# A change to a kernel

A Trainium2 kernel in raw Bass. Each change is traced through the code before it is run; then its result is given, and at the end why.

## The inputs

From the reference program:

~~~python
D_MODEL = 1024
BATCH = 1
SEQ = 256
DEPTH = 4
N_MIXERS = 3
SB_HEADS = 16
SB_HEAD_DIM = D_MODEL // SB_HEADS
SB_BLOCK = 128
SSD_EXPAND = 2
SSD_D_INNER = SSD_EXPAND * D_MODEL
SSD_HEAD_DIM = 64
SSD_HEADS = SSD_D_INNER // SSD_HEAD_DIM
SSD_GROUPS = 8
SSD_HPG = SSD_HEADS // SSD_GROUPS
SSD_STATE = 128
SSD_CONV = 4
SSD_CHUNK = 128
SSD_CONV_DIM = SSD_D_INNER + 2 * SSD_GROUPS * SSD_STATE
SSD_IN_DIM = SSD_D_INNER + SSD_CONV_DIM + SSD_HEADS
SSD_NORM_GROUP = SSD_D_INNER // SSD_GROUPS
SC_WIDTH = 3
D_FF = 2816
RMS_EPS = 1e-6
N_SB_LAYERS = (DEPTH + 2) // 3
N_SSD_LAYERS = (DEPTH + 1) // 3
N_SC_LAYERS = DEPTH // 3
kernel_name = "hybrid_sb_ssd_shortconv_macaron"
_drawn_inputs = setup_inputs
def setup_inputs(seed: int = 0) -> dict:
    key = jax.random.key(seed)
    ks = jax.random.split(key, 24)
    f32 = jnp.float32
    def wn(k, shape, fan_in):
        return jax.random.normal(k, shape, f32) * (fan_in ** -0.5)
    def gain(k, shape):
        return 1.0 + 0.01 * jax.random.normal(k, shape, f32)
    dt0 = jnp.exp(jax.random.uniform(ks[14], (N_SSD_LAYERS, SSD_HEADS), f32)
                  * (np.log(0.1) - np.log(0.001)) + np.log(0.001))
    dt_bias = dt0 + jnp.log(-jnp.expm1(-dt0))
    return {
        "x": jax.random.normal(ks[0], (BATCH, SEQ, D_MODEL), f32),
        "ffn1_norm": gain(ks[1], (DEPTH, D_MODEL)),
        "ffn1_w_gu": wn(ks[2], (DEPTH, D_MODEL, 2 * D_FF), D_MODEL),
        "ffn1_w_down": wn(ks[3], (DEPTH, D_FF, D_MODEL), D_FF),
        "mix_norm": gain(ks[4], (DEPTH, D_MODEL)),
        "ffn2_norm": gain(ks[5], (DEPTH, D_MODEL)),
        "ffn2_w_gu": wn(ks[6], (DEPTH, D_MODEL, 2 * D_FF), D_MODEL),
        "ffn2_w_down": wn(ks[7], (DEPTH, D_FF, D_MODEL), D_FF),
        "sb_w_qkv": wn(ks[8], (N_SB_LAYERS, D_MODEL, 3 * D_MODEL), D_MODEL),
        "sb_w_o": wn(ks[9], (N_SB_LAYERS, D_MODEL, D_MODEL), D_MODEL),
        "ssd_w_in": wn(ks[10], (N_SSD_LAYERS, D_MODEL, SSD_IN_DIM), D_MODEL),
        "ssd_conv_w": wn(ks[11], (N_SSD_LAYERS, SSD_CONV, SSD_CONV_DIM), SSD_CONV),
        "ssd_conv_b": 0.01 * jax.random.normal(ks[12], (N_SSD_LAYERS, SSD_CONV_DIM), f32),
        "ssd_dt_bias": dt_bias,
        "ssd_a_log": jnp.log(jax.random.uniform(ks[15], (N_SSD_LAYERS, SSD_HEADS), f32, 1.0, 16.0)),
        "ssd_d": gain(ks[16], (N_SSD_LAYERS, SSD_HEADS)),
        "ssd_norm": gain(ks[17], (N_SSD_LAYERS, SSD_D_INNER)),
        "ssd_w_out": wn(ks[18], (N_SSD_LAYERS, SSD_D_INNER, D_MODEL), SSD_D_INNER),
        "sc_w_in": wn(ks[19], (N_SC_LAYERS, D_MODEL, 3 * D_MODEL), D_MODEL),
        "sc_conv_w": wn(ks[20], (N_SC_LAYERS, SC_WIDTH, D_MODEL), SC_WIDTH),
        "sc_w_out": wn(ks[21], (N_SC_LAYERS, D_MODEL, D_MODEL), D_MODEL),
        "final_norm": gain(ks[22], (D_MODEL,)),
    }
def setup_inputs(seed=0):
    import zlib
    import numpy as np
    out = dict(_drawn_inputs(seed))
    spreads = {}
    factors = {'ffn1_norm': 5.483,
     'mix_norm': 2.973,
     'ffn2_norm': 7.427,
     'ssd_conv_b': 26.811,
     'ssd_d': 64.0,
     'ssd_norm': 56.256,
     'final_norm': 31.819}
    for name, (base, spread) in spreads.items():
        noise = np.random.default_rng([zlib.crc32(name.encode()), seed]).standard_normal(out[name].shape)
        drawn = base * np.exp(spread * noise) if base else spread * noise
        out[name] = __import__('jax').numpy.asarray(drawn.astype(out[name].dtype))
    for name, factor in factors.items():
        out[name] = (out[name] * factor).astype(out[name].dtype)
    return out
~~~

## The kernel

This version passes the check below. Parts that the changes do not touch are left out, as marked.

~~~python
from contextlib import ExitStack
import concourse.bass as bass
from concourse import mybir
F32 = mybir.dt.float32
F32R = mybir.dt.float32r
ACT = mybir.ActivationFunctionType
ALU = mybir.AluOpType
P = 128
SEQ, D, DFF = 256, 1024, 2816
HALVES = SEQ // P
KD = D // P
NB = D // 512
QUARTERS = NB * HALVES
EPS = 1e-6
HEADS, HEAD_DIM = 16, 64
# ... lines 16 to 28 left out
def unit_col(u):
    return sum(256 if kind == "H" else 512 for kind in UNITS[:u])
def down_parts(u):
    return 1 if UNITS[u] == "H" else 2
def ffn_order():
    order, turned, waiting = [], {}, []
    for u, kind in enumerate(UNITS):
        own = {"P": ("G0", "G1", "U0", "U1"), "H": ("H0", "H1"),
               "S": ("B11", "A1", "B22", "A3", "B21", "A2", "A4")}[kind]
        own = [(u, name) for name in own]
        lead, head = {"P": (1, 2), "H": (1, 2), "S": (2, 3)}[kind]
# ... lines 40 to 45 left out
        if kind == "S" and UNITS[u - 1] == "H":
# ... lines 47 to 54 left out
    return order + waiting + [(u, f"D{j}") for j in range(down_parts(u))], turned
FFN_ORDER, TURNED_AFTER = ffn_order()
N_UNITS, N_SUMS = len(UNITS), UNITS.count("S")
HOME = {"A1": "B11", "A2": "B11", "A3": "B12", "A4": "B21"}
# ... lines 59 to 66 stand in the diff
          ("ffn", 3, 0), ("attention", 3, 1), ("ffn", 3, 1)]
BLOCKS = {"ffn": len(FFN_ORDER), "attention": 4 + 8 + 4, "ssd": 1 + 8 + 16 + 8, "conv": 16 + 4}
def build_trunk(nc, x, ffn1_norm, ffn1_w_gu, ffn1_w_down, mix_norm, ffn2_norm, ffn2_w_gu,
                ffn2_w_down, sb_w_qkv, sb_w_o, ssd_w_in, ssd_conv_w, ssd_conv_b, ssd_dt_bias,
                ssd_a_log, ssd_d, ssd_norm, ssd_w_out, sc_w_in, sc_conv_w, sc_w_out, final_norm,
                out):
    base, total = [], 0
    for kind, _, _ in PHASES:
        base.append(total)
        total += BLOCKS[kind]
    base.append(total)
# ... lines 78 to 83 left out
        return before(p, attention=1, ssd=1, conv=1)
    def raw_base(p):
        return before(p, ssd=3 * SSD_G, conv=2 * KD)
    def chan_base(p):
        return before(p, ssd=4 * SSD_G, conv=KD)
    def tap_base(p):
        return before(p, ssd=3 * 4 * SSD_G, conv=SC_W * KD)
# ... lines 91 to 93 left out
        return before(p, conv=KD)
    def mt_base(p):
        return before(p, attention=KD, ssd=SSD_G, conv=KD)
    def mtp_base(p):
        return before(p, attention=KD, ssd=SSD_G)
# ... lines 99 to 141 left out
    def block_columns(n):
        p = max(q for q in range(n_phases) if base[q] <= n)
        kind, i = PHASES[p][0], n - base[p]
# ... lines 145 to 154 left out
    def place(p, i, name, n_dmas):
        n = base[p] + i
# ... lines 157 to 160 left out
        if name in LAST_USE:
            last_op = base[p] + FFN_ORDER.index((FFN_ORDER[i][0], LAST_USE[name]))
# ... lines 163 to 166 left out
    for p, (kind, _, index) in enumerate(PHASES):
        for i in range(BLOCKS[kind]):
            n = base[p] + i
# ... lines 170 to 186 left out
    with ctx:
        ctx.enter_context(nc.allow_non_contiguous_dma(reason="parameter rows"))
        def sb(name, shape, dt=F32):
            return ctx.enter_context(nc.sbuf_tensor(name, shape, dt))
        def sem(name):
            return ctx.enter_context(nc.semaphore(name))
# ... lines 193 to 201 left out
        N_REST = SSD_INNER // P + SSD_CONV_DIM // P + SC_W * KD
        par = sb("par", [P, N_NORM + N_TAP + N_REST])
        ident = sb("ident", [P, P])
        ones = sb("ones", [P, P])
# ... lines 206 to 212 stand in the diff
        rstd = sb("rstd", [P, 2])
        half_rstd = sb("half_rstd", [P, 2])
        rstd_diag = sb("rstd_diag", [P, HALVES, P])
        rstd_row = sb("rstd_row", [P, SEQ])
# ... lines 217 to 244 left out
        z_soft = area(2 * 384).rearrange("p (b c) -> p b c", b=2)
        softplus = area(2 * 384).rearrange("p (b c) -> p b c", b=2)
        att = area(2 * 384).rearrange("p (b c) -> p b c", b=2)
# ... lines 248 to 268 left out
        dt_bias_bc = sb("dt_bias_bc", [P, SSD_HEADS])
        a_log_bc = sb("a_log_bc", [P, SSD_HEADS])
        d_bc = sb("d_bc", [P, SSD_HEADS])
        dts = sb("dts", [P, 9, CH])
# ... lines 273 to 278 stand in the diff
        dta_lo = sb("dta_lo", [P, CH], F32R)
        upper_r = sb("upper_r", [P, P], F32R)
        acum_t = sb("acum_t", [CH, P])
# ... lines 282 to 286 left out
        bank = [ctx.enter_context(nc.psum_tensor(f"bank{i}", [P, 512], F32)) for i in range(8)]
        up = bank[4:6]
        tb = bank[6:8]
        z_bank = bank[4:7]
# ... lines 291 to 304 left out
        const_zero = sem("const_zero")
        const_done = sem("const_done")
# ... lines 307 to 345 left out
        dt_copied, dt_turned = sem("dt_copied"), sem("dt_turned")
        xd_done = sem("xd_done")
        z_silu = sem("z_silu")
# ... lines 349 to 355 stand in the diff
        dt_act, dt_dve = sem("dt_act"), sem("dt_dve")
        cum2_ps, seg_done, decay_done = sem("cum2_ps"), sem("seg_done"), sem("decay_done")
        acum_t_done, seg_out = sem("acum_t_done"), sem("seg_out")
# ... lines 359 to 372 left out
        def acc_wait(eng, p, i):
            kind = PHASES[p][0]
            if i == 3:
                eng.wait_ge(block_used, base[p + 1])
            elif kind == "ffn":
                eng.wait_ge(acc_ready, before(p, ffn=3, attention=2, ssd=2, conv=2) + i + 1)
            elif i == 1:
                eng.wait_ge(block_used, base[p + 1] - 1)
# ... lines 381 to 402 left out
        def _(sp):
# ... lines 404 to 415 left out
            def load(m):
                p, i, name, _, slot, freed = loads[m]
                kind, layer, index = PHASES[p]
                if freed is not None:
                    sp.wait_ge(lo_done, freed + 1)
                    if slot >= SSD_STAGE_SLOTS and freed < base[after_ssd - 1] <= base[p]:
# ... lines 422 to 453 left out
            sp.dma_start(final_gain, final_norm.rearrange("(a d) -> a d", a=1).to_broadcast([P, D])).then_inc(gain_in, 16)
# ... lines 455 to 461 left out
        def _(pool):
            pool.memset(ident[:, :], 0.0).then_inc(const_zero, 1)
            pool.wait_ge(const_zero, 1)
            pool.affine_select(out=ident[:, :], in_=ident[:, :], compare_op=ALU.not_equal, fill=1.0,
                               base=0, pattern=[[-1, P]], channel_multiplier=1).then_inc(const_done, 1)
            pool.memset(neg_half[:, :], -0.5).then_inc(const_zero, 1)
            pool.memset(ones[:, :], 1.0).then_inc(const_zero, 1)
# ... lines 469 to 483 stand in the diff
            pool.dma_start(a_log_bc[:, :], ssd_a_log.to_broadcast([P, SSD_HEADS])).then_inc(bc_in, 16)
            pool.dma_start(d_bc[:, :], ssd_d.to_broadcast([P, SSD_HEADS])).then_inc(bc_in, 16)
            def root(mean, t, result, step_sem, first, done, scale):
                pool.tensor_scalar(t[:, 2:4], mean, scale, EPS, ALU.mult, ALU.add).then_inc(step_sem, 1)
                pool.wait_ge(step_sem, first)
                pool.tensor_tensor(result, t[:, 2:4], neg_half[:, :], ALU.pow).then_inc(done, 1)
            def phase_rstd(p):
                pool.wait_ge(sq_done, QUARTERS * (p + 1))
                pool.tensor_tensor(ms[:, 0:2], ss[:, 0:2], ss[:, 2:4], ALU.add).then_inc(rms_step, 1)
# ... lines 493 to 497 left out
                if PHASES[p][0] == "ffn":
                    pool.tensor_scalar(half_rstd[:, :], rstd[:, :], 0.5, None, ALU.mult).then_inc(half_done, 1)
# ... lines 500 to 502 left out
                for h in range(HALVES):
                    pool.tensor_scalar(rstd_diag[:, h, :], ident[:, :], rstd[:, h:h + 1], None,
                                       ALU.mult).then_inc(diag_done, 1)
# ... lines 506 to 513 left out
            def weight_sums(p):
                _, layer, index = PHASES[p]
                w_gu = (ffn1_w_gu, ffn2_w_gu)[index][layer]
                for u in range(N_UNITS):
# ... lines 518 to 522 left out
                    pool.dma_start(stage[other][:, :].rearrange("p (k c) -> p k c", k=4), b22,
                                   accum_op=ALU.add).then_inc(a3_in, 16)
                    pool.wait_ge(lo_done, base[p] + FFN_ORDER.index((u, "A1")) + 1)
                    pool.dma_start(stage[to][:, :].rearrange("p (k c) -> p k c", k=4), b22,
                                   accum_op=ALU.add).then_inc(a2_in, 16)
            for p in range(n_phases + 1):
# ... lines 529 to 531 left out
                if p < n_phases and PHASES[p][0] == "ssd":
# ... lines 533 to 539 left out
                    for q in range(4):
                        if q >= 1:
                            pool.wait_ge(block_used, base[p] + 4 + q)
                        rows_ = seg_rows[16 * q:16 * (q + 1), :].rearrange("(a h) l -> a (h l)", a=1)
                        pool.dma_start(decay[:, q // 2, 4 * (q % 2):4 * (q % 2 + 1), :, :].rearrange("p g r l -> p (g r l)"),
                                       rows_.to_broadcast([P, 16 * P])).then_inc(seg_in[q], 16)
                    for g in range(SSD_G):
# ... lines 547 to 550 left out
                        for c in range(2):
                            d = decay[:, c, g, :, :]
                            pool.tensor_tensor(d, d, cb[:, c:c + 1, :].to_broadcast([P, SSD_HPG, P]),
                                               ALU.mult).then_inc(wdec_done, 1)
                    y_root(SSD_G - 1)
        @block.scalar
        def _(act):
            def split(n):
                if n >= total:
                    return
                s, q, c = slot_of[n], n % SPLIT_SLOTS, block_columns(n)
                p = max(r for r in range(n_phases) if base[r] <= n)
                u, name = FFN_ORDER[n - base[p]] if PHASES[p][0] == "ffn" else (0, None)
                sums = sums_before(nth("ffn", p), u)
                if name in SUM_STEP:
                    act.wait_ge(w_summed, len(SUM_STEP) * sums + SUM_STEP[name])
                elif name == "A2":
                    act.wait_ge(a2_in, 16 * (sums + 1))
                elif name == "A3":
                    act.wait_ge(a3_in, 16 * (sums + 1))
                else:
                    act.wait_ge(stage_in[s], loaded[n])
                if n >= SPLIT_SLOTS:
                    act.wait_ge(block_used, n - SPLIT_SLOTS + 1)
                act.activation(w_hi[q][:, 0:c], stage[s][:, 0:c], ACT.Copy).then_inc(hi_done, 1)
# ... lines 576 to 611 left out
            def ffn(p):
                f, b0 = nth("ffn", p), base[p]
# ... lines 614 to 639 left out
                def released(u, name, i):
                    if name == "G1":
                        silu(u, i, 512, lambda h: bank[4 + h][:, :])
                    elif name == "H1":
                        silu(u, i, 256, lambda h: bank[4 + h][:, 0:256])
                    elif name == "B11":
                        part(p1, bank[4], i)
                    elif name == "A1":
                        part(p5, bank[5], i)
                    elif name == "A2":
# ... lines 650 to 653 left out
                def released_by_sums(u, name):
# ... lines 655 to 657 left out
                    elif name == "A4" and u == N_UNITS - 1:
# ... lines 659 to 670 left out
            def attention(p):
                a = nth("attention", p)
                b0 = base[p]
# ... lines 674 to 690 left out
                def attend(h):
                    act.wait_ge(log_att_done, HEADS * a + h + 1)
                    act.activation(att[:, h % 2, :], att[:, h % 2, :], ACT.Exp).then_inc(att_done, 1)
# ... lines 694 to 697 left out
                for j in range(4):
                    split(b0 + 8 + 2 * j)
                    for m in range(HEADS_PER_J):
                        h = HEADS_PER_J * j + m
                        H = HEADS * a + h
                        if h >= 5 and h % 2:
                            o_hi((h - 5) // 2)
                        act.wait_ge(z_ps, H + 1)
                        act.activation(z_soft[:, h % 2, :], z_bank[h % 3][:, 0:384], ACT.Abs).then_inc(abs_done, 1)
                        act.wait_ge(abs_done, H + 1)
                        act.activation(z_soft[:, h % 2, :], z_soft[:, h % 2, :], ACT.Exp, scale=-1.0).then_inc(exp_done, 1)
                        act.wait_ge(exp_done, H + 1)
# ... lines 710 to 722 stand in the diff
            def ssd(p):
                b0 = base[p]
                split(b0 + 2)
                rstd_row_copy(p)
# ... lines 727 to 838 left out
            def conv_mixer(p):
                b0 = base[p]
# ... lines 841 to 867 left out
        def _(dve):
            def split(n):
                if n >= total:
                    return
                s, q, c = slot_of[n], n % SPLIT_SLOTS, block_columns(n)
                dve.wait_ge(hi_done, n + 1)
                dve.tensor_tensor(w_lo[q][:, 0:c], stage[s][:, 0:c], w_hi[q][:, 0:c].bitcast(F32),
                                  ALU.subtract).then_inc(lo_done, 1)
            def by_column(columns, rest):
                return columns.unsqueeze(2).to_broadcast([P, columns.shape[1], rest])
            def update(p, i):
# ... lines 879 to 884 left out
                dve.scalar_tensor_tensor(xq, acc(i)[:, :], half_rstd[:, h:h + 1] if kind == "ffn" else 1.0, xq,
                                         ALU.mult, ALU.add).then_inc(x_updated, 1)
            def entry(p):
# ... lines 888 to 891 left out
                def gain(i):
                    n = i // 2
                    dve.wait_ge(xt_ps, QUARTERS * p + i + 1)
                    dve.tensor_tensor(xg[:, i, :].rearrange("p (k t) -> p k t", k=4),
                                      tb[i % 2][:, :].rearrange("p (k t) -> p k t", k=4),
                                      by_column(par[:, gains(p) + 4 * n:gains(p) + 4 * (n + 1)], P),
                                      ALU.mult).then_inc(xg_done, 1)
# ... lines 899 to 903 left out
                if kind is not None:
# ... lines 905 to 915 left out
                    split(base[p] + 1)
# ... lines 917 to 924 left out
                for h in range(HALVES):
                    for n in range(NB):
                        cols = slice(512 * n, 512 * (n + 1))
                        dve.scalar_tensor_tensor(xn[:, h, cols], x_res[:, h, cols], rstd[:, h:h + 1],
                                                 final_gain[:, cols], ALU.mult, ALU.mult).then_inc(xn_done, 1)
            def ffn(p):
                f, b0 = nth("ffn", p), base[p]
                def hidden(u, i, cols, source):
                    for h in range(HALVES):
                        dve.wait_ge(silu_done, 2 * (N_UNITS * f + u) + h + 1)
                        dve.wait_ge(block_used, b0 + i + 1)
                        dve.tensor_tensor(hid[:, h, 0:cols], source(h), sg[:, h, 0:cols], ALU.mult).then_inc(gated, 1)
                def hidden_summed(u, h):
                    dve.wait_ge(silu_done, 2 * (N_UNITS * f + u) + h + 1)
                    dve.wait_ge(part_summed, 5 * sums_before(f, u) + (2, 5)[h])
                    dve.tensor_tensor(hid[:, h, :], hid[:, h, :], sg[:, h, :], ALU.mult).then_inc(gated, 1)
# ... lines 941 to 949 left out
                def weight_sum(u, name):
# ... lines 951 to 955 left out
                    elif name == "A3":
                        dve.wait_ge(stage_in[home[p, u, "B22"][0]], home[p, u, "B22"][1])
                        to, a, b = w("B12"), w("B22"), w("B12")
                    elif name == "A2":
# ... lines 960 to 966 left out
                    dve.tensor_tensor(to, a, b, ALU.add).then_inc(w_summed, 1)
                def x_sums():
                    for i, (a, b, op) in enumerate(((xg[:, 1, :], xg[:, 3, :], ALU.subtract),
                                                    (x_sum[:, 0, :], xg[:, 0, :], ALU.subtract),
                                                    (xg[:, 0, :], xg[:, 1, :], ALU.subtract),
                                                    (xg[:, 2, :], x_sum[:, 1, :], ALU.add))):
# ... lines 973 to 981 left out
                def released(u, name, i):
                    if name == "U1":
                        hidden(u, i, 512, lambda h: bank[6 + h][:, :])
                    elif name == "H1":
                        hidden(u, i, 256, lambda h: bank[4 + h][:, 256:512])
                    elif name == "A3":
                        dve.wait_ge(block_used, b0 + i + 1)
                        part_sum(u, p57, p5, bank[6][:, :], 2, ALU.subtract)
                    elif name == "B21":
                        dve.wait_ge(block_used, b0 + i + 1)
                        part_sum(u, hid[:, 0, :], bank[7][:, :], p1, 1, ALU.add)
                    elif name == "A2":
# ... lines 994 to 996 left out
                    elif name == "A4":
                        dve.wait_ge(block_used, b0 + i + 1)
                        part_sum(u, hid[:, 1, :], bank[6][:, :], p16, 3, ALU.add)
# ... lines 1000 to 1008 left out
                for i in range(len(FFN_ORDER)):
# ... lines 1010 to 1015 left out
                    if i + 2 < len(FFN_ORDER):
# ... lines 1017 to 1019 left out
                        elif name == "A3" and not BY_DMA:
                            weight_sum(u, "A2")
                        elif name == "B21":
# ... lines 1023 to 1025 left out
            def attention(p):
                a, b0 = nth("attention", p), base[p]
                for i in range(2, 8):
                    split(b0 + i)
                def qk_scale(j, c):
                    if c < 2:
                        dve.wait_ge(qk_ps, 3 * (4 * a + j) + 2)
                    else:
                        dve.wait_ge(block_used, b0 + 4 + 2 * j + 2)
                    qk = bank[c // 2][:, SEQ * (c % 2):SEQ * (c % 2 + 1)]
                    if c < 2:
                        dve.scalar_tensor_tensor(q_t[:, j % 2, c, :], qk, HEAD_DIM ** -0.5,
                                                 rstd_row[:, :], ALU.mult, ALU.mult).then_inc(qk_done, 1)
                        return
                    if j == 0:
                        dve.wait_ge(padded, 3 * a + 1)
                    for e in range(2):
                        r = slice(HEAD_DIM * e, HEAD_DIM * (e + 1))
                        mm = dve.tensor_tensor(k_t[r, j % 2, c % 2, e, :], qk[r, :], rstd_row[r, :], ALU.mult)
# ... lines 1045 to 1056 stand in the diff
                                      mt_hi[:, pair, :].bitcast(F32), ALU.subtract).then_inc(mt_lo_done, 1)
                dve.wait_ge(row_done, rows_before(p) + 1)
# ... lines 1059 to 1093 stand in the diff
            def ssd(p):
                b0 = base[p]
                split(b0 + 2)
                row = lambda k: dts[:, k, :]
                both = lambda v: v.unsqueeze(1).to_broadcast([P, 2, SSD_HEADS])
                pair = lambda v: v.rearrange("p (c h) -> p c h", c=2)
                dve.wait_ge(row_done, rows_before(p) + 1)
                for i in range(QUARTERS):
                    h = i % 2
                    x4 = xg[:, i, :].rearrange("p (k t) -> p k t", k=4)
                    dve.tensor_tensor(x4, x4, rstd_row[:, h * P:(h + 1) * P].unsqueeze(1).to_broadcast([P, 4, P]),
                                      ALU.mult).then_inc(xs_scaled, 1)
# ... lines 1106 to 1111 left out
                for h in range(HALVES):
                    cols = slice(SSD_HEADS * h, SSD_HEADS * (h + 1))
                    mm = dve.scalar_tensor_tensor(row(0)[:, cols], bank[1][:, cols], rstd[:, h:h + 1], dt_bias_bc[:, :],
                                                  ALU.mult, ALU.add)
                mm.then_inc(dt_dve, 1)
                dve.wait_ge(dt_act, 3)
                chain(dt_dve, 2, dve.tensor_scalar(row(4), row(2), 1.0, None, ALU.add))
# ... lines 1119 to 1121 left out
                chain(dt_dve, 6, dve.tensor_tensor(row(5), row(1), row(2), ALU.mult))
                chain(dt_dve, 7, dve.scalar_tensor_tensor(row(4), row(0), 0.0, row(3), ALU.max, ALU.add))
                chain(dt_dve, 8, dve.tensor_tensor(row(6), row(4), row(5), ALU.add))
                dve.wait_ge(dt_act, 4)
                dve.scalar_tensor_tensor(pair(row(0)), pair(row(6)), -1.0, both(dts[:, 8, 0:SSD_HEADS]),
                                         ALU.mult, ALU.mult).then_inc(dt_dve, 1)
                chain(dta_split, 1, dve.tensor_scalar(upper_r[:, :], upper[:, :], 1.0, None, ALU.mult))
                dve.wait_ge(dt_dve, 9)
                chain(dta_split, 2, dve.tensor_scalar(dta_hi[:, :], row(0), 1.0, None, ALU.mult))
# ... lines 1131 to 1153 left out
                def taps(g, c0):
                    for i in range(1, SSD_CONV):
                        for c in (c0, c0 + 1):
# ... lines 1157 to 1161 left out
                            dve.scalar_tensor_tensor(chan[:, c, i:SEQ], bank[c][:, 0:SEQ - i], par[:, t:t + 1],
                                                     chan[:, c, i:SEQ], ALU.mult, ALU.add).then_inc(tap_done, 1)
                def heads(v):
                    return v.rearrange("p (r d) -> p r d", r=SSD_HPG)
                def y_rows(g):
# ... lines 1167 to 1169 left out
                    dve.tensor_tensor(y_sb[:, 0, :], up[0][:, 0:256], xd[:, 0, :], ALU.add).then_inc(y_step, 1)
                    dve.tensor_tensor(heads(y_sb[:, 1, :]), heads(up[1][:, 256:512]),
                                      by_column(e_off[:, h0:h0 + SSD_HPG], SSD_P), ALU.mult).then_inc(y_step, 1)
                    chain(y_step, 5 * g + 3, dve.tensor_tensor(xd[:, 1, :], up[0][:, 256:512], xd[:, 1, :], ALU.add))
                    chain(y_step, 5 * g + 4, dve.tensor_tensor(y_sb[:, 1, :], y_sb[:, 1, :], xd[:, 1, :], ALU.add))
                    dve.wait_ge(z_silu, g + 1)
                    dve.tensor_tensor(y_sb[:, :, :], y_sb[:, :, :], z_sb[:, :, 256 * g:256 * (g + 1)],
                                      ALU.mult).then_inc(y_step, 1)
                def y_lo(g):
                    dve.wait_ge(mt_hi_done, mt_base(p) + g + 1)
                    for c in range(2):
                        k = YNORM + 2 * g + c
                        last = dve.scalar_tensor_tensor(mt_lo[:, 2 * g + c, :], up[0][:, c * SEQ:(c + 1) * SEQ],
                                                        par[:, k:k + 1], mt_hi[:, 2 * g + c, :].bitcast(F32),
                                                        ALU.mult, ALU.subtract)
# ... lines 1185 to 1187 left out
                for g in range(SSD_G):
# ... lines 1189 to 1194 left out
                    for h in range(HALVES):
                        col = SSD_HEADS * h + h0
                        dve.tensor_tensor(heads(xdt[:, h, :]), heads(tb[0][:, 256 * h:256 * (h + 1)]),
                                          by_column(dts[:, 6, col:col + SSD_HPG], SSD_P),
                                          ALU.mult).then_inc(xdt_done, 1)
                    dve.wait_ge(tok_act, g + 1)
                    dve.wait_ge(tok_ps, 2 * g + 2)
                    dve.tensor_tensor(cb[:, :, :], tb[1][:, 0:256].rearrange("p (c l) -> p c l", c=2),
                                      upper[:, :].unsqueeze(1).to_broadcast([P, 2, P]), ALU.mult).then_inc(tok_dve, 1)
                    dve.wait_ge(xdt_done, 2 * g + 1)
                    dve.wait_ge(dt_act, 7)
                    dve.tensor_tensor(heads(x_end), heads(xdt[:, 0, :]),
                                      by_column(to_end[:, h0:h0 + SSD_HPG], SSD_P), ALU.mult).then_inc(tok_dve, 1)
# ... lines 1208 to 1212 left out
                    dve.tensor_tensor(xd.rearrange("p h (r d) -> p h r d", r=SSD_HPG),
                                      tb[0][:, :].rearrange("p (h r d) -> p h r d", h=2, r=SSD_HPG),
                                      d_bc[:, h0:h0 + SSD_HPG].unsqueeze(1).unsqueeze(3)
                                      .to_broadcast([P, 2, SSD_HPG, SSD_P]), ALU.mult).then_inc(xd_done, 1)
# ... lines 1217 to 1222 left out
            def conv_mixer(p):
                b0 = base[p]
# ... lines 1225 to 1229 left out
                for j in range(KD):
# ... lines 1231 to 1233 left out
                    if j == 0:
                        dve.wait_ge(row_done, rows_before(p) + 1)
                        chain(squared_done, 1, dve.tensor_tensor(rstd_squared, rstd_row[:, :], rstd_row[:, :], ALU.mult))
                    dve.tensor_tensor(c_sb[:, b, :], bank[5 * b][:, 0:SEQ], rstd_squared, ALU.mult).then_inc(chan_done, 1)
                    dve.wait_ge(raw_ps, raw_base(p) + 2 * j + 2)
                    dve.wait_ge(chan_done, chan_base(p) + j + 1)
                    dve.tensor_tensor(ch[:, b, :], bank[5 * b + 1][:, 0:SEQ], c_sb[:, b, :], ALU.mult).then_inc(tap_done, 1)
# ... lines 1241 to 1243 left out
                    for i in range(1, SC_W):
                        t = SCTAPS + (SC_W - 1 - i) * KD + j
                        dve.scalar_tensor_tensor(u_sb[:, b, i:SEQ], ch[:, b, 0:SEQ - i], par[:, t:t + 1],
                                                 u_sb[:, b, i:SEQ], ALU.mult, ALU.add).then_inc(tap_done, 1)
                        dve.wait_ge(tap_done, tap_base(p) + 3 * j + i + 1)
                    dve.tensor_tensor(u_sb[:, b, :], u_sb[:, b, :], rstd_row[:, :], ALU.mult).then_inc(u_normed, 1)
                    dve.wait_ge(u_normed, nth("conv", p) * KD + j + 1)
                    dve.wait_ge(block_used, b0 + 2 * j + 2)
                    dve.tensor_tensor(bu[:, b, :], bank[5 * b + 2][:, 0:SEQ], u_sb[:, b, :], ALU.mult).then_inc(mt_src, 1)
                    if j < KD - 1:
                        split(b0 + 4 + 2 * j)
                bu_lo(KD - 1)
                for i in range(18, 21):
                    split(b0 + i)
            dve.wait_ge(par_sb, 1)
# ... lines 1259 to 1267 stand in the diff
        def _(pe):
            PASSES = ((0, 0), (0, 1), (1, 0))
            def parts_of(first):
                return (PASSES[:2], PASSES[2:]) if first else (PASSES,)
# ... lines 1272 to 1275 left out
            def w_stationary(out_, x_, w, passes, start, stop):
                for a, b in passes:
                    mm = pe.matmul(out_, w[b], x_[a], start=start and (a, b) == (0, 0), stop=stop and (a, b) == (1, 0),
                                   skip_group_check=True)
# ... lines 1280 to 1287 left out
            def transpose_entry(p, i):
# ... lines 1289 to 1297 left out
                for k in range(4):
                    xk = x_res[:, h, 512 * n + k * P:512 * n + (k + 1) * P]
                    mm = pe.transpose(tb[i % 2][:, k * P:(k + 1) * P], xk, ident[:, :])
# ... lines 1301 to 1306 left out
                    for i in range(QUARTERS - 1):
                        transpose_entry(p, i)
            def entry_last(p):
# ... lines 1310 to 1316 stand in the diff
                    mm = pe.matmul(tb[1][:, h * P:(h + 1) * P], ones[:, :], rstd_diag[:, h, :], start=True, stop=True)
                mm.then_inc(row_ps, 1)
            def ffn(p):
                f, b0 = nth("ffn", p), base[p]
                def gate_banks_free(u):
# ... lines 1322 to 1325 left out
                    elif UNITS[u - 1] == "H":
# ... lines 1327 to 1357 left out
                def product(n, out_, x_, start, stop):
                    for k in range(4):
                        x, w = x_(k), w_pair(n, 512 * k, 512)
                        for a, b in PASSES:
                            mm = pe.matmul(out_[:, :], x[a], w[b], start=start and k == 0 and (a, b) == (0, 0),
                                           stop=stop and k == 3 and (a, b) == (1, 0), skip_group_check=True)
# ... lines 1364 to 1385 left out
                def hidden_transpose(u):
                    pe.wait_ge(gated, 2 * (N_UNITS * f + u + 1))
                    for b in range(down_parts(u)):
                        for c in range(2):
                            for h in range(HALVES):
                                col = P * (2 * b + c)
                                mm = pe.transpose(tb[b][:, c * SEQ + h * P:c * SEQ + (h + 1) * P],
                                                  hid[:, h, col:col + P], ident[:, :])
                        mm.then_inc(ht_ps, 1)
                for i, (u, name) in enumerate(FFN_ORDER):
# ... lines 1396 to 1402 left out
                    elif name in ("G0", "G1", "H0", "H1"):
# ... lines 1404 to 1406 left out
                    elif name in ("U0", "U1"):
# ... lines 1408 to 1410 left out
                    elif name == "B11":
                        gate_banks_free(u)
                        product(n, bank[4], x_part(0, 0), True, True)
                    elif name == "A1":
                        pe.wait_ge(xs_lo_done, 4 * (f + 1))
                        product(n, bank[5], x_sum_part(0), True, True)
                    elif name == "B22":
                        pe.wait_ge(part_copied, 3 * sums_before(f, u) + 2)
                        product(n, bank[5], x_sum_part(3), False, True)
                    elif name == "A3":
                        up_banks_free(u)
                        product(n, bank[6], x_sum_part(2), True, True)
                    elif name == "B21":
                        product(n, bank[7], x_part(0, 1), True, True)
                    elif name == "A2":
                        product(n, bank[4], x_sum_part(1), False, True)
                    elif name == "A4":
# ... lines 1428 to 1434 left out
            def out_part(p, kq, nb, h, ks=range(4)):
                kind = PHASES[p][0]
                first, nk = out_blocks(kind)
                n, i = base[p] + first + NB * kq + nb, 2 * nb + h
# ... lines 1439 to 1442 left out
                elif h == 0 and ks[0] == 0:
# ... lines 1444 to 1452 left out
                elif kq == nk - 1:
# ... lines 1454 to 1467 left out
            def attention(p):
                a, b0 = nth("attention", p), base[p]
# ... lines 1470 to 1501 left out
                def scores(h):
                    j, m = divmod(h, HEADS_PER_J)
                    H = HEADS * a + h
                    pe.wait_ge(qk_done, 4 * (4 * a + j + 1))
                    if h >= 3:
                        pe.wait_ge(log_att_done, H - 2)
                    elif h == 0:
                        pe.wait_ge(v_done, 4 * a + 2)
                    elif h == 2:
# ... lines 1511 to 1526 stand in the diff
                                  skip_group_check=True)
                    for part in (sp_hi, sp_lo):
                        mm = pe.matmul(z[:, P:SEQ], neg_ones_r[:, :], part[:, h % 3, SEQ:SEQ + P], start=False, stop=True,
                                       skip_group_check=True)
                    mm.then_inc(cum_ps, 1)
                def values(h):
                    j, m = divmod(h, HEADS_PER_J)
                    pe.wait_ge(att_done, HEADS * a + h + 1)
# ... lines 1535 to 1539 left out
                    w = att[:, h % 2, :]
                    v = lambda kb: v_sb[:, kb, P * h:P * (h + 1)]
                    o = o_bank(pair)[:, 0:SEQ]
                    pe.matmul(o[:, 0:SEQ], v(0), w[:, 0:SEQ], start=h % 2 == 0, stop=True, skip_group_check=True)
                    mm = pe.matmul(o[:, P:SEQ], v(1), w[:, SEQ:SEQ + P], start=False, stop=True, skip_group_check=True)
                    if h % 2:
                        mm.then_inc(mt_ps, 1)
                def fill(parts):
                    for e in parts:
# ... lines 1549 to 1551 left out
                        elif kq == 0 and i == 3:
# ... lines 1553 to 1556 left out
                for h in range(HEADS):
# ... lines 1558 to 1561 left out
                    else:
                        fill(FILLERS[m])
# ... lines 1564 to 1568 left out
                fill(LAST_FILLERS[0])
                cumulate(HEADS - 2)
                values(HEADS - 3)
                fill(LAST_FILLERS[1])
                cumulate(HEADS - 1)
                values(HEADS - 2)
                fill(LAST_FILLERS[2])
                values(HEADS - 1)
                fill(LAST_FILLERS[3])
                for i in range(QUARTERS):
                    out_part(p, 1, i // 2, i % 2, range(2, 4))
            def ssd(p):
                b0 = base[p]
# ... lines 1582 to 1592 left out
                def dt_turn():
                    pe.wait_ge(dt_copied, 1)
                    for h in range(HALVES):
                        mm = pe.transpose(bank[1][:, SSD_HEADS * h:SSD_HEADS * (h + 1)], dt_chan[:, h * P:(h + 1) * P],
                                          ident[0:SSD_HEADS, 0:SSD_HEADS])
# ... lines 1598 to 1608 left out
                for nb in range(4):
                    for kh in range(2):
# ... lines 1611 to 1614 left out
                        for passes in parts_of(n == b0):
                            for h in range(HALVES):
                                if n == b0 and PASSES[0] in passes:
                                    pe.wait_ge(xt_hi_done, QUARTERS * p + h + 1)
                                elif n == b0:
# ... lines 1620 to 1648 left out
                def x_to_tokens(g):
# ... lines 1650 to 1654 left out
                    for h in range(HALVES):
                        for c in range(2):
                            mm = pe.transpose(tb[0][:, 256 * h + P * c:256 * h + P * (c + 1)],
                                              chan[:, c, h * P:(h + 1) * P], ident[:, :])
                    mm.then_inc(tok_ps, 1)
                def scores(g):
# ... lines 1661 to 1664 left out
                    pe.transpose(tb[1][:, 256:384], chan[:, 2, 0:P], ident[:, :]).then_inc(tok_ps, 1)
# ... lines 1666 to 1685 left out
                def y_transpose(g):
                    pe.wait_ge(y_done, 2 * (g + 1))
                    for c in range(2):
                        for h in range(HALVES):
                            mm = pe.transpose(up[0][:, c * SEQ + h * P:c * SEQ + (h + 1) * P],
                                              y_sb[:, h, c * P:(c + 1) * P], ident[:, :])
# ... lines 1692 to 1694 left out
                for g in range(SSD_G):
                    def stream(slices):
                        for s in slices:
                            if g + 1 < SSD_G:
                                xbc_slice(g + 1, s)
                            elif s % 2 == 0:
# ... lines 1701 to 1754 left out
            pe.wait_ge(const_done, 1)
# ... lines 1756 to 1778 left out
~~~

## The check

Each version is built for the chip and then run in the instruction-level simulator with its race detector on. The run must end, and the outputs must be finite and agree with the reference within bounds. A version can fail by a data race, a semaphore race, a deadlock, NaN or inf, wrong values, a read of memory that it has not written, or a refusal by the build. The simulator fills memory that was never written with NaN and refuses most reads of bytes that still belong to an earlier tile. The race detector takes semaphore waits and drains, with what follows from them, as order. Queue order serves between TensorE's matmuls and transposes, except in the row-tile case below; on another engine it does not order a compute instruction's write after an earlier compute instruction's read, whatever the distance. It also counts as data races, when nothing orders them, two engines on one PSUM bank and 32-partition quadrant, reads included; two matmuls from different row tiles of one tiling mode into one bank and quadrant; and two Pool instructions in which different Q7 cores both read or both write the same 16 partitions, the cores being counted from each operand's start partition. A wait on an engine's compute instruction covers its earlier compute instructions. Most reads of SBUF or PSUM bytes last written under another tensor's name are refused, padding included.

## Change 1, to the kernel above

~~~diff
--- before.py
+++ after.py
@@ -59,8 +59,8 @@
 LAST_USE = {"B11": "A2", "B12": "A3", "B22": "B22", "B21": "A4"}
 BY_DMA = 1
 SUM_STEP = {"A1": 1, "A4": 2}
-FILLERS = ((0, 1), (2,), (3,), (4,))
-LAST_FILLERS = ((5, 6), (7, 8), (9, 10), (11,))
+FILLERS = ((0, 1), (2, 3), (4,), (5,))
+LAST_FILLERS = ((6, 7), (8, 9), (10,), (11,))
 PHASES = [("ffn", 0, 0), ("attention", 0, 0), ("ffn", 0, 1),
           ("ffn", 1, 0), ("ssd", 1, 0), ("ffn", 1, 1),
           ("ffn", 2, 0), ("conv", 2, 0), ("ffn", 2, 1),
@@ -206,7 +206,6 @@
         upper = sb("upper", [P, P])
         neg_lower = sb("neg_lower", [P, P])
         neg_ones = sb("neg_ones", [P, P])
-        keep = sb("keep", [P, P])
         bar = sb("bar", [P, P])
         ss = sb("ss", [P, QUARTERS])
         ms = sb("ms", [P, 4])
@@ -273,6 +272,8 @@
         acum = sb("acum", [P, CH])
         neg_lower_r = sb("neg_lower_r", [P, P], F32R)
         neg_ones_r = sb("neg_ones_r", [P, P], F32R)
+        ident_r = sb("ident_r", [P, P], F32R)
+        bar_r = sb("bar_r", [P, P], F32R)
         sp_hi, sp_lo = (m[:, KD:KD + 5, :].rearrange("p k t -> p (k t)")[:, 0:3 * 384].rearrange("p (b c) -> p b c", b=3)
                         for m in (mt_hi, mt_lo))
         dta_hi = sb("dta_hi", [P, CH], F32R)
@@ -349,7 +350,7 @@
         v_ps, v_done = sem("v_ps"), sem("v_done")
         qk_ps, qk_done = sem("qk_ps"), sem("qk_done")
         z_ps, abs_done, exp_done, ln_done = sem("z_ps"), sem("abs_done"), sem("exp_done"), sem("ln_done")
-        sp_step, sp_masked, sp_hi_done, sp_done = sem("sp_step"), sem("sp_masked"), sem("sp_hi_done"), sem("sp_done")
+        sp_ready, sp_hi_done, sp_done = sem("sp_ready"), sem("sp_hi_done"), sem("sp_done")
         const_rounded = sem("const_rounded")
         padded = sem("padded")
         cum_ps, log_att_done, att_done = sem("cum_ps"), sem("log_att_done"), sem("att_done")
@@ -469,15 +470,12 @@
             pool.memset(upper[:, :], 1.0).then_inc(const_zero, 1)
             pool.memset(neg_lower[:, :], -1.0).then_inc(const_zero, 1)
             pool.memset(neg_ones[:, :], -1.0).then_inc(const_zero, 1)
-            pool.memset(keep[:, :], 1.0).then_inc(const_zero, 1)
             pool.memset(bar[:, :], 0.0).then_inc(const_zero, 1)
-            pool.wait_ge(const_zero, 8)
+            pool.wait_ge(const_zero, 7)
             pool.affine_select(out=upper[:, :], in_=upper[:, :], compare_op=ALU.is_ge, fill=0.0,
                                base=0, pattern=[[1, P]], channel_multiplier=-1).then_inc(const_done, 1)
             pool.affine_select(out=neg_lower[:, :], in_=neg_lower[:, :], compare_op=ALU.is_ge, fill=0.0,
                                base=0, pattern=[[-1, P]], channel_multiplier=1).then_inc(const_done, 1)
-            pool.affine_select(out=keep[:, :], in_=keep[:, :], compare_op=ALU.is_gt, fill=0.0,
-                               base=0, pattern=[[1, P]], channel_multiplier=-1).then_inc(const_done, 1)
             pool.affine_select(out=bar[:, :], in_=bar[:, :], compare_op=ALU.is_gt, fill=-1e30,
                                base=0, pattern=[[1, P]], channel_multiplier=-1).then_inc(const_done, 1)
             pool.dma_start(dt_bias_bc[:, :], ssd_dt_bias.to_broadcast([P, SSD_HEADS])).then_inc(bc_in, 16)
@@ -710,13 +708,13 @@
                         act.activation(z_soft[:, h % 2, :], z_soft[:, h % 2, :], ACT.Ln, bias=1.0).then_inc(ln_done, 1)
                         if h >= 2:
                             attend(h - 2)
-                        act.wait_ge(sp_masked, H + 1)
+                        act.wait_ge(sp_ready, H + 1)
                         act.activation(sp_hi[:, h % 3, :], softplus[:, h % 2, :], ACT.Copy).then_inc(sp_hi_done, 1)
-                        if m == (1 if j < 3 else 3):
+                        if m == 1:
                             split(b0 + 9 + 2 * j)
+                split(b0 + 16)
                 attend(HEADS - 2)
                 o_hi(6)
-                split(b0 + 16)
                 attend(HEADS - 1)
                 o_hi(7)
                 split(b0 + 17)
@@ -1045,12 +1043,8 @@
                     mm.then_inc(qk_done, 1)
                 def weigh(h):
                     dve.wait_ge(cum_ps, HEADS * a + h + 1)
-                    e = att[:, h % 2, :].rearrange("p (b c) -> p b c", b=3)
-                    z = z_bank[h % 3][:, 0:384].rearrange("p (b c) -> p b c", b=3)
-                    dve.scalar_tensor_tensor(e[:, 0:3:2, :], z[:, 0:3:2, :], 0.0,
-                                             bar[:, :].unsqueeze(1).to_broadcast([P, 2, P]), ALU.min, ALU.add)\
-                       .then_inc(sp_step, 1)
-                    dve.tensor_scalar(e[:, 1, :], z[:, 1, :], 0.0, None, ALU.min).then_inc(log_att_done, 1)
+                    dve.tensor_scalar(att[:, h % 2, :], z_bank[h % 3][:, 0:384], 0.0, None,
+                                      ALU.min).then_inc(log_att_done, 1)
                 def o_lo(pair):
                     dve.wait_ge(mt_hi_done, mt_base(p) + pair + 1)
                     dve.tensor_tensor(mt_lo[:, pair, :], o_bank(pair)[:, 0:SEQ],
@@ -1059,35 +1053,32 @@
                 for c in range(4):
                     qk_scale(0, c)
                 for j in range(4):
-                    split(b0 + 8 + 2 * j)
                     for m in range(HEADS_PER_J):
                         h = HEADS_PER_J * j + m
                         H = HEADS * a + h
+                        if h >= 2:
+                            weigh(h - 2)
                         if h >= 5 and h % 2:
                             o_lo((h - 5) // 2)
-                        if j < 3 and m >= 2:
-                            qk_scale(j + 1, 2 * m - 4)
-                            qk_scale(j + 1, 2 * m - 3)
-                        if h >= 2:
-                            weigh(h - 2)
+                        if m in (0, 2):
+                            split(b0 + 8 + 2 * j + m // 2)
+                        elif m == 3 and j < 3:
+                            qk_scale(j + 1, 2)
+                            qk_scale(j + 1, 3)
                         dve.wait_ge(ln_done, H + 1)
                         dve.scalar_tensor_tensor(softplus[:, h % 2, :], z_bank[h % 3][:, 0:384], 0.0,
-                                                 z_soft[:, h % 2, :], ALU.max, ALU.add).then_inc(sp_step, 1)
-                        dve.wait_ge(sp_step, HEADS * 2 * a + h + 1 + max(0, h - 1))
-                        diag = softplus[:, h % 2, :].rearrange("p (b c) -> p b c", b=3)[:, 0:3:2, :]
-                        dve.tensor_tensor(diag, diag, keep[:, :].unsqueeze(1).to_broadcast([P, 2, P]),
-                                          ALU.mult).then_inc(sp_masked, 1)
+                                                 z_soft[:, h % 2, :], ALU.max, ALU.add).then_inc(sp_ready, 1)
                         dve.wait_ge(sp_hi_done, H + 1)
                         dve.tensor_tensor(sp_lo[:, h % 3, :], softplus[:, h % 2, :], sp_hi[:, h % 3, :].bitcast(F32),
                                           ALU.subtract).then_inc(sp_done, 1)
                         if m == 2 and j < 3:
-                            split(b0 + 9 + 2 * j)
+                            qk_scale(j + 1, 0)
+                            qk_scale(j + 1, 1)
                 weigh(HEADS - 2)
-                split(b0 + 15)
                 o_lo(6)
                 weigh(HEADS - 1)
+                o_lo(7)
                 split(b0 + 16)
-                o_lo(7)
             def chain(semaphore, value, instruction):
                 instruction.then_inc(semaphore, 1)
                 dve.wait_ge(semaphore, value)
@@ -1259,9 +1250,11 @@
             for p, (kind, _, _) in enumerate(PHASES):
                 entry(p)
                 if p == 0:
-                    dve.wait_ge(const_done, 5)
+                    dve.wait_ge(const_done, 4)
                     dve.tensor_copy(neg_lower_r[:, :], neg_lower[:, :]).then_inc(const_rounded, 1)
                     dve.tensor_copy(neg_ones_r[:, :], neg_ones[:, :]).then_inc(const_rounded, 1)
+                    dve.tensor_copy(ident_r[:, :], ident[:, :]).then_inc(const_rounded, 1)
+                    dve.tensor_copy(bar_r[:, :], bar[:, :]).then_inc(const_rounded, 1)
                 {"ffn": ffn, "attention": attention, "ssd": ssd, "conv": conv_mixer}[kind](p)
             entry(n_phases)
         @block.tensor
@@ -1310,7 +1303,7 @@
                 transpose_entry(p, QUARTERS - 1)
             def rstd_to_row(p):
                 if rows_before(p) == 0:
-                    pe.wait_ge(const_done, 5)
+                    pe.wait_ge(const_done, 4)
                 pe.wait_ge(diag_done, 2 * rows_before(p) + 2)
                 pe.wait_ge(xg_done, QUARTERS * (p + 1))
                 for h in range(HALVES):
@@ -1511,16 +1504,18 @@
                         pe.wait_ge(v_done, 4 * a + 3)
                     if h == 0:
                         pe.wait_ge(padded, 3 * (a + 1))
+                        pe.wait_ge(const_rounded, 4)
                     kk, qq = k_t[:, j % 2, m // 2, m % 2, :], q_t[:, j % 2, m // 2, :]
                     z = z_bank[h % 3]
                     pe.matmul(z[:, 0:SEQ], kk[:, 0:P], qq, start=True, stop=True, skip_group_check=True)
                     pe.matmul(z[:, SEQ:SEQ + P], kk[:, P:SEQ], qq[:, P:SEQ], start=False, stop=True,
+                              skip_group_check=True)
+                    pe.matmul(z[:, 0:SEQ + P].rearrange("p (b c) -> p b c", b=3)[:, 0:3:2, :], ident_r[:, :],
+                              bar_r[:, :].unsqueeze(1).to_broadcast([P, 2, P]), start=False, stop=True,
                               skip_group_check=True).then_inc(z_ps, 1)
                 def cumulate(h):
                     H = HEADS * a + h
                     pe.wait_ge(sp_done, H + 1)
-                    if H == 0:
-                        pe.wait_ge(const_rounded, 2)
                     z = z_bank[h % 3]
                     for part in (sp_hi, sp_lo):
                         pe.matmul(z[:, 0:SEQ + P], neg_lower_r[:, :], part[:, h % 3, :], start=False, stop=True,
~~~

### Trace

1. The diff in order.
 - FILLERS/LAST_FILLERS: the same parts 0 to 11, shifted between heads 12 to 15 and the tail.
 - `keep` leaves SBUF (512 B per partition); `ident_r` and `bar_r`, [P,P] F32R, enter (1024 B).
 - `sp_step` and `sp_masked` become `sp_ready`.
 - Pool drops one memset and one select; the waits become 7 and 4.
 - ACT waits `sp_ready`; split(b0+15) moves to m==1, split(b0+16) ahead of attend(14).
 - DVE: `weigh` is one instruction, `weigh` comes before `o_lo` and `split`, qk_scale moves, the mask multiply goes.
 - DVE prepares two more rounded constants; PE waits `const_rounded, 4` and adds a third matmul into z.

2. Constants. Do the counts match? `const_zero` is incremented by ident, neg_half, ones, upper, neg_lower, neg_ones and bar: seven. `const_done` comes from the selects on ident, upper, neg_lower and bar: four. Waits of 7 and 4 therefore mean all of them. Both DVE and PE visible waits of 5 became 4. Other waits of 5 would lie in left-out lines.

3. New operands. `dve.tensor_copy(ident_r...)` and `bar_r` write all 128x128 values after `const_done, 4`, under their own names, as F32R. PE reads them in scores(0) after `pe.wait_ge(const_rounded, 4)`, and four copies increment it. The matmul has a 128x128 stationary operand, 2x128 = 256 moving columns and a 2x128 output, inside one 2 KiB bank. The step-0 dim on the moving side is a later free dim, not dim 0. Net growth is 512 B; the total cannot be formed from the printed lines.

4. Does the mask add rather than overwrite? The first matmul with start=True clears the bank's bits and sets those of columns 0 to 255. The second, start=False, overwrites 256 to 383 and sets theirs. The third, start=False, hits columns 0-127 and 256-383, whose bits are set, so it adds, as the Trainium skill's PSUM page states. ident.T @ bar gives bar[key, query]: 0 where query > key, -1e30 elsewhere, the same condition as `keep`. Columns 128-255 (key block 0, query block 1) stay unmasked, as before.

5. Can -1e30 make a NaN? Abs gives 1e30, Exp with scale -1 gives 0, Ln(0+1) gives 0, and max(-1e30, 0)+0 gives 0. So softplus is 0 exactly where `keep` used to zero it. hi and lo are 0. Cumulation adds finite numbers; min leaves about -1e30; the final Exp gives 0. The off-diagonal ident products are 0 times a finite number. Values agree with the old form, in which bar was added at `weigh`.

6. Removed waits: `sp_step` and `sp_masked`. The DVE softplus write is read by ACT after `sp_ready, H+1`, one increment per head. DVE's own sp_lo read comes after `sp_hi_done, H+1`, which follows from `sp_ready`; the skill's VectorE warning about a same-engine read-after-write is met by that wait.

7. Softplus slot reuse: does softplus(h) overwrite h%2 while DVE's sp_lo(h-2) still reads it? sp_lo(h-2) increments `sp_done`, cumulate(h-2) waits for it and raises `cum_ps`, and weigh(h-2), now first in iteration h, waits `cum_ps`. For h=2: weigh(0) precedes softplus(2). Closed. z_soft[h%2]: ACT's Abs(h) follows its wait on `sp_ready` for h-1, which covers softplus(h-2).

8. att reuse. weigh(15) writes slot 1 after cum_ps of cumulate(15); the tail places values(13) before cumulate(15) on PE, so its read is covered. z reuse: scores(h) waits `log_att_done, H - 2`, meaning weigh(h-3); the earlier DVE softplus reads are covered too. ACT's Abs read is ordered before softplus by `ln_done`. No bank overlap of engines appears.

9. Deadlock from `weigh` moving ahead of `o_lo` and `split`. The tail shows the pattern fill, cumulate(k), values(k-1); going back one trip, loop trip h would have fill, cumulate(h-2), values(h-3), though lines 1564 to 1568 are left out. Question: does a fill in trip h need something DVE now issues after weigh(h-2)?
 - h=12: parts 0,1. DVE is finished through h=11, so o_lo(3) and splits 12 (h=8) and 13 (h=10) are done. The first half of the out projection needs pairs 0-3 and blocks 12, 13.
 - h=13: parts 2,3, same inputs.
 - LAST_FILLERS[0], parts 6,7: cumulate(13) is past, so DVE reaches h=15, with o_lo(5) and split(b0+15) (h=14) complete. Parts 8 to 11 come later still.
 The mapping of a part number to (kq, i, ks), and the wait under `elif kq == 0 and i == 3`, are in left-out lines.

10. ACT's moved splits. split(b0+15) after h=13 needs `block_used` of b0+16-SPLIT_SLOTS, a constant left out. The old code put split(b0+16) before attend(15), while block 14 cannot complete until pair 7 exists; so at least three slots are implied. Worst case, block 12 must be used: PE can reach trip 15's fill (parts 4,5) with sp_done(12), attend(11) and weigh(11), none of which needs ACT past that split. split(b0+16) needs at worst block 13; if that ends by part 7, it is inside LAST_FILLERS[0], ahead of any need for attend(14). DVE's split(b0+15) at h=14 follows ACT's at h=13.

11. qk_scale. For j=0: (1,0),(1,1) end trip h=2, and (1,2),(1,3) come in h=3 after weigh(1). scores(4) needs `qk_done, 8`; PE's trip 3 supplies cumulate(1) first, and ACT is not behind any of them. The middle j=1 behaves alike at h=6,7. j=3 has none. Blocks 8 and 9 are split at h=0 and h=2, before their use in j=1; ACT made hi at j's start and after m=1.

12. Tail. DVE: weigh(14), o_lo(6), weigh(15), o_lo(7), split(16). o_hi(6) needs values(13), which precedes cumulate(15); attend(15) needs weigh(15), and weigh(15) needs only cumulate(15) and o_lo(6). o_hi(7) then needs values(15). No cycle. `lo_done` stays in order: 14, 15, 16.

13. Weighing: the mask moved consistently, every removed wait has a replacement chain, and the counts agree. The riskiest access is softplus(h) over sp_lo(h-2)'s read, closed by `dve.wait_ge(cum_ps, HEADS * a + h + 1)` in weigh(h-2), now ahead of it. What remains open is the reordering against left-out fill waits. The forecast is a pass.

Verdict before the run: it passes the check (chance of passing: 83 in 100).

### Result

The version passed the check. It also gave the right result on a Trainium2 chip.

## Why change 1 passed

A near version deadlocked:

~~~text
DeadlockException: Deadlock detected!
simulate(): machine quiescent with 15 timeline(s) still parked — deadlock:
  Core 0: PE is stuck at I-8187 (EventSemaphore, just before kernel.py:1310): const_done (Sem117) is 4 and must be >= 5. Everything found on this core that adds to it has run; PL I-966 (TensorScalarAffineSelect, kernel.py:479) is the last in program order.
  Core 0: PL is stuck at I-1009 (TensorTensor, k
~~~

From that version to this one:

~~~diff
--- before.py
+++ after.py
@@ -1304,5 +1304,5 @@
             def rstd_to_row(p):
                 if rows_before(p) == 0:
-                    pe.wait_ge(const_done, 5)
+                    pe.wait_ge(const_done, 4)
                 pe.wait_ge(diag_done, 2 * rows_before(p) + 2)
                 pe.wait_ge(xg_done, QUARTERS * (p + 1))
~~~

The change removes the `keep` select, so `const_done` now ends at 4: one increment each from the selects on `ident`, `upper`, `neg_lower` and `bar`. Every wait that asked for 5 must fall with it. DVE's wait before the four copies does, and so does PE's in `rstd_to_row`: `pe.wait_ge(const_done, 4)`.

The near version differs in that line alone. Its message has PE at `const_done (Sem117) is 4 and must be >= 5`, says everything that adds to the semaphore has run, and names PL I-966, an affine select, as the last adder. PE then never reaches `row_ps`, and 15 timelines park. Pool's stuck I-1009 is likely downstream; the message is cut there. The rule, that a wait above the sum of all increments never ends, comes from the code and the message.

The mask's move into the scores holds too. The third matmul runs with `start=False` after `z[:, 0:SEQ]` (start=True) and `z[:, SEQ:SEQ + P]` have set the bits of columns 0 to 383, so by the Trainium skill's PSUM page it adds. PE first waits `const_rounded, 4`, which four copies meet. `weigh(h - 2)` still precedes the softplus write, as it did before the change, and its `cum_ps` wait covers the earlier `sp_lo` read of that slot.

The trace in hindsight. The forecast was right, and step 2 decided it: its count of four `const_done` increments against waits of 4 is what the near run tests. Steps 4, 5 and 7 close the mask and the slot reuse.

Step 10 is false in "trip 15's fill (parts 4,5)": with the new `FILLERS`, trip 14 takes part 4 and trip 15 takes part 5 only. The conclusion does not change. Step 13 is wrong in "now ahead of it": the old code already ran `weigh(h - 2)` before the softplus write of trip h, and the change only moved it ahead of `o_lo`, `split` and `qk_scale` in that trip.

Steps 9 and 10 rested on left-out lines: the mapping of parts, the loop body and `SPLIT_SLOTS`. The pass settles their open doubt about deadlock for this order, and step 2's about other `const_done` waits; the SBUF total in step 3 also fitted.

To carry over. When a change deletes an instruction that increments a shared semaphore, recount all remaining increments and check every wait on it on every engine, including ones far from the edit, such as PE's first-use wait in `rstd_to_row`.
